# A change to a kernel

A Trainium2 kernel in raw Bass. Each change is traced through the code before it is run; then its result is given, and at the end why.

## The inputs

From the reference program:

~~~python
D_MODEL = 1024
BATCH = 1
SEQ = 256
DEPTH = 1
MEM_LEN = 256
HEAD_DIM = 64
Q_BLOCK = 128
EPS = 1e-6
SB_HEADS = 8
SB_WIDTH = SB_HEADS * HEAD_DIM
DIL_CONFIG = ((128, 1), (512, 4), (2048, 16))
N_DIL_GROUPS = 3
DIL_HEADS_PER_GROUP = 4
DIL_HEADS = N_DIL_GROUPS * DIL_HEADS_PER_GROUP
DIL_WIDTH = DIL_HEADS * HEAD_DIM
DIL_OUT_WIDTH = DIL_HEADS_PER_GROUP * HEAD_DIM
DIL_STREAM_KEYS = 128
ALIBI_MAX_BIAS = 8.0
MEM_HEADS = 4
MEM_HEAD_DIM = 128
MEM_WIDTH = MEM_HEADS * MEM_HEAD_DIM
N_BRANCHES = 3
IN_WIDTH = 3 * SB_WIDTH + 3 * DIL_WIDTH + MEM_WIDTH
IN_SPLITS = (SB_WIDTH, 2 * SB_WIDTH, 3 * SB_WIDTH,
             3 * SB_WIDTH + DIL_WIDTH, 3 * SB_WIDTH + 2 * DIL_WIDTH, 3 * SB_WIDTH + 3 * DIL_WIDTH)
PEER_HEADS = 8
PEER_KEYS = 128
PEER_EXPERTS = PEER_KEYS * PEER_KEYS
PEER_TOPK = 16
PEER_QDIM = 256
PEER_HALF = PEER_QDIM // 2
PEER_CHUNK = 128
DEPTH_2 = 2
GRID_W = 64
CTX_LEN = 256
N_MIXERS = 2
N_A_LAYERS = (DEPTH_2 + 1) // 2
CHUNK = 64
N_MOD = 6
def setup_inputs(seed=0):
    out = dict(first_inputs(seed))
    for name, value in second_inputs(seed + 1).items():
        if name != "x":
            out[name + "_2"] = value
    return out
def setup_inputs(seed=0):
    import zlib
    import numpy as np
    out = dict(_drawn_inputs(seed))
    spreads = {}
    factors = {'g_mix': 4.783,
     'g_mem': 8.0,
     'g_q_dil': 8.0,
     'g_k_dil': 8.0,
     'g_q_mem': 8.0,
     'g_k_mem': 8.0,
     'b_gate': 8.0,
     'g_ffn': 7.588,
     'norm_mix_g_2': 6.476,
     'norm_ffn_g_2': 8.0,
     'final_norm_g_2': 19.918,
     'mlstm_conv_b_2': 24.742,
     'mlstm_igate_b_2': 8.0,
     'mlstm_head_norm_g_2': 8.0,
     'ret_group_norm_g_2': 21.617}
    for name, (base, spread) in spreads.items():
        noise = np.random.default_rng([zlib.crc32(name.encode()), seed]).standard_normal(out[name].shape)
        drawn = base * np.exp(spread * noise) if base else spread * noise
        out[name] = __import__('jax').numpy.asarray(drawn.astype(out[name].dtype))
    for name, factor in factors.items():
        out[name] = (out[name] * factor).astype(out[name].dtype)
    return out
~~~

## The kernel

This version passes the check below. Parts that the changes do not touch are left out, as marked.

~~~python
from contextlib import ExitStack
import numpy as np
import concourse.bass as bass
from concourse import mybir
F32 = mybir.dt.float32
I32 = mybir.dt.int32
U32 = mybir.dt.uint32
ALU = mybir.AluOpType
ACT = mybir.ActivationFunctionType
AX = mybir.AxisListType
P = 128
D = 1024
# ... lines 13 to 16 left out
SLOTS = 6
EARLY = 4
SLOT = 4096
FIRST_MODS = 4
# ... lines 21 to 28 left out
PEER_HEADS, PEER_KEYS, PEER_TOPK = 8, 128, 16
EXPERTS = 16
CAPACITY = 2 * T // EXPERTS
# ... lines 32 to 35 left out
R_WORK = R_RING + SLOTS * SLOT
# ... lines 37 to 41 left out
    plan, at = {}, 0
# ... lines 43 to 46 left out
COLUMNS, N_COLUMNS = column_plan()
class Steps:
    def __init__(self, sem):
        self.sem, self.n = sem, 0
    def after(self, eng, ins):
# ... lines 52 to 59 left out
class Kernel:
    def __init__(self, nc, ctx, dram):
        self.nc, self.scope, self.dram = nc, ctx, dram
        self.scoped = []
        self.release = {}
        self.used = set()
        self.numbers = {}
        self.tables = []
        self.loads, self.issued, self.stage, self.peer_done = [], 0, {}, False
        self.slot_of, self.round_of, self.before = [], [], []
# ... lines 70 to 73 left out
    def col(self, name):
        return self.cols[:, COLUMNS[name][0]:COLUMNS[name][1]]
class Tile:
    def __init__(self, pairs, n, load, m, row, dst, gate, bias, s, c, needs):
        self.pairs, self.n, self.load, self.m, self.row = pairs, n, load, m, row
        self.dst, self.gate, self.bias, self.s, self.c = dst, gate, bias, s, c
        self.needs = needs
class Shared:
    def __init__(self, sem):
        self.sem, self.base = sem, 0
    def at(self, n):
        return self.sem, self.base + n
def setup(nc, ctx, dram):
    k = Kernel(nc, ctx, dram)
    def sb(name, shape, dt=F32):
        return ctx.enter_context(nc.sbuf_tensor(name, shape, dt))
    k.big = sb("big", [P, BIG])
    k.ps = ctx.enter_context(nc.psum_tensor("ps", [P, BANKS, 512], F32))
# ... lines 92 to 102 left out
    k.step_v = Steps(k.sem("vector_steps"))
    k.step_a = Steps(k.sem("scalar_steps"))
    k.step_p = Steps(k.sem("pool_steps"))
    k.slot_loaded = [k.sem(f"slot{s}_loaded") for s in range(SLOTS)]
# ... lines 107 to 111 left out
def work(k, at, n):
    assert at + n <= BIG - R_WORK, (at, n)
    return k.big[:, R_WORK + at:R_WORK + at + n]
def place_loads(k):
    rounds, last = [0] * SLOTS, [None] * SLOTS
    first, mods = k.stage["a_in"] + 1, k.stage["ada"]
    for n in range(len(k.loads)):
        s = (n - first + 2) % SLOTS if n >= first else n % 2 if n >= mods else n % EARLY
# ... lines 120 to 126 left out
def plan_loads(k):
# ... lines 128 to 132 left out
    def tiles(name, w, n0, n1, step=512):
        v = w.rearrange("(c p) n -> p c n", p=P)
        for a in range(n0, n1, step):
# ... lines 136 to 154 left out
    def modulations(n0, n1):
        for layer, a in ada[n0:n1]:
            tiles("ada", d["ada_w_2"][layer], a, a + 512)
    tiles("peer_q", d["w_peer_q"][0], 0, 2048)
    modulations(0, FIRST_MODS)
# ... lines 160 to 162 left out
    tiles("a_in", d["mlstm_w_in_2"][0], 0, 3072)
    modulations(FIRST_MODS, len(ada))
# ... lines 165 to 170 left out
def issue(k, eng, upto):
    upto = min(upto, len(k.loads) if k.peer_done else k.stage["a_in"] + 1)
    for n in range(k.issued, upto):
# ... lines 174 to 177 left out
        else:
            assert m is None or m in k.used, (n, m)
# ... lines 180 to 189 left out
def rsqrt(k, eng, v, r, tmp):
    st = k.step_v.after
# ... lines 192 to 197 left out
def constants(k):
    nc, d = k.nc, k.dram
    k.loaded = {name: k.sem(f"{name}_loaded") for name in ("mem", "x", "columns")}
# ... lines 201 to 204 left out
    with nc.Block(no_gpsimd_drain=True) as block:
        @block.sync
        def _(sp):
            for dst, name in ((mem, "mem"), (k.x, "x")):
                sp.dma_start(dst, d[name][0].rearrange("(a p) d -> p a d", p=P)).then_inc(k.loaded[name], 16)
            sp.dma_start(k.cols[:], d["columns"]).then_inc(k.loaded["columns"], 16)
        @block.gpsimd
        def _(pool):
            st = k.step_p.after
# ... lines 214 to 226 left out
def norm_transpose(k, name, tiles, xn, hts, affine, upto=0, needs=(), clear=None):
# ... lines 228 to 231 left out
    with nc.Block(no_gpsimd_drain=True) as block:
        @block.vector
        def _(dve):
            st = k.step_v.after
# ... lines 236 to 255 left out
        def _(act):
            if needs:
                act.wait_ge(k.loaded["columns"], 16)
            for c in range(C):
                act.wait_ge(*full.at(c + 1))
                for s, (scale, shift) in enumerate(affine):
                    last = act.activation(hts[s][:, c, :], k.ps[:, c % 4, s * T:s * T + T], ACT.Identity,
                                          scale=scale[:, c:c + 1], bias=0.0 if shift is None else shift[:, c:c + 1])
# ... lines 264 to 272 left out
def gemm(k, name, tiles, evac, upto, engine="act", banks=4, beside=None, between=None, behind=None,
         after=None, rows=0, pool=None, sync=None):
    nc = k.nc
    full, free = k.shared["tile_full"], k.shared["tile_free"]
    def bank(i):
        t = tiles[i]
        return k.ps[t.row:t.row + t.m, i % banks, 0:t.n]
    def stored(eng, i):
        eng.wait_ge(*free.at(i + 1))
    def empty(eng):
        for i, t in enumerate(tiles):
# ... lines 284 to 286 left out
            evac(eng, t, bank(i)).then_inc(free.sem, 1)
            if engine == "dve" and i < rows:
                k.expert_rows.vector(eng, 1)
            if between:
                between(eng, i, stored)
        if after:
            after[0](eng)
    with nc.Block(no_gpsimd_drain=True) as block:
        @block.tensor
        def _(pe):
            seen = None
            for i, t in enumerate(tiles):
                if t.load is not None and t.load != seen:
                    arrived(k, pe, t.load)
                    seen = t.load
                if t.needs is not None:
                    stored(pe, t.needs)
                if i >= banks:
                    pe.wait_ge(*free.at(i - banks + 1))
# ... lines 306 to 308 left out
                if t.load is not None:
                    k.release[t.load] = full.at(i + 1)
                if behind:
                    behind(pe, i)
            if after:
                after[1](pe)
# ... lines 315 to 318 left out
        if beside:
            @block.vector
            def _(dve):
                beside(dve, stored)
        elif rows and engine == "act":
            @block.vector
            def _(dve):
                k.expert_rows.vector(dve, rows)
        if rows:
            @block.gpsimd
            def _(eng):
                k.expert_rows.pool(eng, rows)
                if pool:
                    pool(eng)
        @block.sync
        def _(sp):
            for dst, src, loaded in k.tables:
                sp.dma_start(dst, src).then_inc(loaded, 16)
            issue(k, sp, upto)
            if sync:
                sync(sp)
            for _, _, loaded in k.tables:
                sp.wait_ge(loaded, 16)
    k.tables = []
    retire(k)
    full.base, free.base = full.base + len(tiles), free.base + len(tiles)
def tile(pairs, n, load=None, m=P, row=0, dst=None, gate=None, bias=None, s=None, c=None, needs=None):
    return Tile(pairs, n, load, m, row, dst, gate, bias, s, c, needs)
def weights(k, n, step):
    w = slot(k, n)
# ... lines 349 to 357 stand in the diff
    def scalar_start(self, act):
        act.activation(self.sc, self.k.col("cvec"), ACT.Sigmoid).then_inc(self.ready, 1)
    def scalar(self, act, a):
        i = a - self.first
        act.wait_ge(self.full, i + 1)
        if i >= 2:
            act.wait_ge(self.turned, i - 1)
        act.activation(self.res[i % 2], self.k.ps[:, self.banks[i % 2], :], ACT.Copy).then_inc(self.kept, 1)
    def vector_start(self, dve):
        k, pick = self.k, self.pick
        st = k.step_v.after
        for b in self.banks:
            dve.memset(k.ps[:, b, :], 0.0).then_inc(self.done, 1)
        st(dve, dve.tensor_tensor(pick, k.ident[:, 0:2], k.ident[:, 32:34], ALU.add))
        st(dve, dve.tensor_tensor(pick, pick, k.ident[:, 64:66], ALU.add))
        dve.tensor_tensor(pick, pick, k.ident[:, 96:98], ALU.add).then_inc(self.done, 1)
        dve.wait_ge(self.ready, 1)
        dve.tensor_tensor(self.sc, self.sc, k.col("cvec"), ALU.mult).then_inc(self.done, 1)
    def vector_end(self, dve):
        k = self.k
        dve.wait_ge(self.turned, self.last - self.first)
        for layer in range(2):
            n0, n1 = (4 * min(max(a - 12 * layer, 0), 12) for a in (self.first, self.last))
            if n0 < n1:
                at = 2 * (48 * layer + n0 - 4 * self.first)
                bias = k.col("ada_b")[:, 48 * layer + n0:48 * layer + n1]
                k.step_v.after(dve, dve.tensor_tensor(
                    k.mod[:, layer, n0:n1, :],
                    self.out[:, at:at + 2 * (n1 - n0)].rearrange("p (n s) -> p n s", s=2),
                    bias.unsqueeze(2).to_broadcast([P, n1 - n0, 2]), ALU.add))
    def turn_rows(self, pe, a):
        i = a - self.first
        pe.wait_ge(self.kept, i + 1)
        for b in range(4):
            at = 2 * (4 * i + b)
            last = pe.matmul(self.out[:, at:at + 2], self.res[i % 2][:, b * P:(b + 1) * P], self.pick,
                             start=True, stop=True)
        last.then_inc(self.turned, 1)
    def tensor(self, pe, a):
        k = self.k
        i = a - self.first
# ... lines 399 to 405 left out
        for c in range(C):
            q = 32 * (c % 4)
            last = pe.matmul(k.ps[q:q + 2, self.banks[i % 2], :], self.sc[:, 2 * c:2 * c + 2], w[:, c, :],
# ... lines 409 to 411 left out
class ExpertRows:
# ... lines 413 to 415 left out
    def __init__(self, k):
        self.k = k
        self.u = k.dram["peer_u_t"].rearrange("j p c i -> p j (c i)")
        self.rows = k.nc.dram_tensor("peer_rows", (PEER_KEYS * PEER_KEYS, D), F32, kind="Internal").ap()
        out = self.rows.rearrange("(m a) (q w) -> q a m w", a=32, q=4)
        self.out = [out[q] for q in range(4)]
        places = [R_CTX] + [R_RING + EARLY * SLOT + 2048 * b for b in range(4)]
        buf = [k.big[:, at:at + 2048] for at in places]
        self.flat = [b.rearrange("p (j n) -> p j n", j=2) for b in buf[0:self.IN]]
        self.src = [b.rearrange("p (j c i w) -> p j c i w", j=2, c=C, i=4) for b in buf[0:self.IN]]
        self.dst = [b.rearrange("p (j i c w) -> p j i c w", j=2, c=C, i=4) for b in buf[self.IN:]]
        self.loaded = [k.sem(f"rows_loaded{b}") for b in range(self.IN)]
        self.stored = [k.sem(f"rows_stored{b}") for b in range(self.OUT)]
        self.turned = k.sem("rows_turned")
        self.fetched, self.sent, self.made = 0, 0, 0
    def fetch(self, pool, upto):
        for n in range(self.fetched, min(upto, self.UNITS)):
            if n >= self.IN:
                pool.wait_ge(self.turned, 2 * (n - self.IN + 1))
            pool.dma_start(self.flat[n % self.IN], self.u[:, 2 * n:2 * n + 2, :]).then_inc(self.loaded[n % self.IN], 16)
            self.fetched = n + 1
    def pool(self, pool, n):
        self.fetch(pool, self.sent + self.IN)
        for m in range(self.sent, self.sent + n):
            pool.wait_ge(self.turned, 2 * (m + 1))
# ... lines 441 to 445 left out
    def vector(self, dve, n):
        for m in range(self.made, self.made + n):
# ... lines 448 to 450 left out
            for j in range(2):
                dve.transpose(self.dst[m % self.OUT][:, j].rearrange("p i c w -> p c i w"), self.src[m % self.IN][:, j])\
                   .then_inc(self.turned, 1)
        self.made += n
class StickBreaking:
    PAIRS = SB_HEADS // 2
    W = 384
    def __init__(self, k):
        self.k = k
        (self.z_full, self.logs, self.sp_ready, self.bet_full, self.zb_ready, self.exped, self.a_ready, self.o_full,
         self.o_done) = (k.sem(f"sb_{s}") for s in ("scores", "logs", "softplus", "between", "exponent", "exp",
                                                    "weights", "out", "stored"))
        def buffers(at):
            return [work(k, at + 2 * self.W * b, 2 * self.W).rearrange("p (h w) -> p h w", h=2) for b in range(2)]
        self.A, self.B, self.M = buffers(0), buffers(4096), buffers(16896)
        self.mask = work(k, 18432, self.W)
        k.o_sb = work(k, 18944, 1024).rearrange("p (c t) -> p c t", c=4)
# ... lines 468 to 485 left out
    def tensor_out(self, pe, g):
        k, A = self.k, self.A[g % 2]
        pe.wait_ge(self.a_ready, g + 1)
        if g:
            pe.wait_ge(self.o_done, g)
        for j in range(2):
            h, off = 2 * g + j, SB_DIM * j
            v = k.tok[:, :, h * SB_DIM:(h + 1) * SB_DIM]
            out = k.ps[off:off + SB_DIM, 7, :]
            pe.matmul(out[:, 0:P], v[:, 0, :], A[:, j, 0:P], start=True, stop=True)
            pe.matmul(out[:, P:T], v[:, 0, :], A[:, j, P:T], start=True, stop=False)
            last = pe.matmul(out[:, P:T], v[:, 1, :], A[:, j, T:self.W], start=False, stop=True)
        last.then_inc(self.o_full, 1)
    def scalar_logs(self, act, g):
        k, st = self.k, self.k.step_a.after
# ... lines 501 to 504 left out
        st(act, act.activation(A, A, ACT.Exp, scale=-1.0))
        act.activation(A, A, ACT.Ln, bias=1.0).then_inc(self.logs, 1)
    def scalar_exp(self, act, g):
        act.wait_ge(self.zb_ready, g + 1)
        act.activation(self.A[g % 2], self.B[g % 2], ACT.Exp).then_inc(self.exped, 1)
# ... lines 510 to 512 left out
    def vector_mask(self, dve):
        k, mask, st = self.k, self.mask, self.k.step_v.after
# ... lines 515 to 517 left out
    def vector(self, dve, g):
        k, st = self.k, self.k.step_v.after
# ... lines 520 to 530 left out
def first_projections(k):
# ... lines 532 to 539 left out
    norm_transpose(k, "first", rows_of(mem) + rows_of(k.x), rows_of(mn) + rows_of(xn), [mht, k.ht],
                   [(k.col("g_mem"), None), (k.col("g_mix"), None)], EARLY, needs=("mem", "x"))
    tiles = []
# ... lines 543 to 573 left out
    def behind(pe, i):
# ... lines 575 to 582 left out
    def between(act, i, stored):
# ... lines 584 to 590 left out
    def beside(dve, stored):
# ... lines 592 to 599 left out
    gemm(k, "proj", tiles, lambda eng, t, ps: eng.activation(t.dst, ps, ACT.Copy), p0 + 9 + EARLY, banks=3,
         beside=beside, between=between, behind=behind,
         rows=ahead + each * sb.PAIRS)
def head_norms(k, tile_of):
# ... lines 604 to 608 left out
    def norms(dve, stored, r):
        st = k.step_v.after
# ... lines 611 to 613 left out
        at = 0
# ... lines 615 to 622 left out
        at = 0
# ... lines 624 to 656 left out
def softmax_attentions(k):
    nc = k.nc
    scores, soft, turned, copied, out_full, out_done, exped, maxed, idx_made = (
        k.sem(f"sm_{s}") for s in ("scores", "normed", "turned", "copied", "out", "stored", "exp", "max", "index"))
    S = [work(k, at, 768) for at in (6144, 6912, 12288)]
# ... lines 662 to 681 left out
    with nc.Block(no_gpsimd_drain=True) as block:
# ... lines 683 to 687 left out
        def _(pe):
# ... lines 689 to 705 left out
            for i, u in enumerate(units):
# ... lines 707 to 718 left out
                last.then_inc(turned, 1)
# ... lines 720 to 734 left out
        def _(dve):
            st = k.step_v.after
# ... lines 737 to 749 left out
            def biased(i):
                kind, h, t = u = units[i]
                dve.wait_ge(scores, i + 1)
                if i >= 3:
                    dve.wait_ge(turned, i - 2)
# ... lines 755 to 780 left out
        def _(act):
# ... lines 782 to 799 left out
            for i, u in enumerate(units):
                if i + 1 < len(units):
                    exp(i + 1)
                act.wait_ge(turned, i + 1)
# ... lines 804 to 810 left out
def gated_merge(k):
# ... lines 812 to 817 left out
    tiles = []
# ... lines 819 to 828 left out
    gemm(k, "branches", tiles, lambda eng, t, ps: eng.activation(t.dst, ps, ACT.Copy), k.stage["gate"] + EARLY,
# ... lines 830 to 877 left out
    n0 = k.stage["mix_out"]
    tiles = []
# ... lines 880 to 910 left out
class Selection:
    def __init__(self, k):
        K, H = PEER_TOPK, PEER_HEADS
        self.k = k
        self.sc = work(k, 10240, 4096).rearrange("p (a h n) -> p a h n", a=TT, h=16)
        self.vals = work(k, 4096, 512).rearrange("p (a h n) -> p a h n", a=TT, h=16)
        self.inds = work(k, 4608, 512).bitcast(U32).rearrange("p (a h n) -> p a h n", a=TT, h=16)
        self.indf = work(k, 5120, 64).rearrange("p (s a n) -> p s a n", s=2, a=TT)
        self.tops = work(k, 5632, 256).rearrange("p (a h n) -> p a h n", a=TT, h=H)
        self.pos = work(k, 5888, 256).bitcast(U32).rearrange("p (a h n) -> p a h n", a=TT, h=H)
        self.rest = (work(k, 6144, P), work(k, 8064, P))
        self.cand = (work(k, 6272, 256), work(k, 3584, 256))
        self.rest2 = (work(k, 6528, 256), work(k, 3840, 256))
        self.half = work(k, 6784, 64).bitcast(U32).rearrange("p (s a n) -> p s a n", s=2, a=TT)
        self.halff = work(k, 7040, 64).rearrange("p (s a n) -> p s a n", s=2, a=TT)
        self.pick = work(k, 7296, 512).rearrange("p (s h m) -> p s h m", s=2, h=H)
        self.gate = work(k, 7808, 256).rearrange("p (a h n) -> p a h n", a=TT, h=H)
        self.one_hot = work(k, 19200, 1024).rearrange("p (s n m) -> p s n m", s=2 * TT, n=K)
        self.wide = work(k, 5184, 64)
        self.index = work(k, 18480, 512).bitcast(I32).rearrange("p (s h m) -> p s h m", s=2, h=H)
        self.sums, self.inv = k.small[:, 0:TT], k.small[:, 16:16 + TT]
        self.shifted, self.exped, self.indexed, self.picked = (
            k.sem(f"select_{s}") for s in ("shifted", "exp", "index", "picked"))
# ... lines 934 to 989 left out
    def scalar_exp(self, act, head):
        act.wait_ge(self.shifted, head + 1)
        act.activation(self.gate[:, :, head, :], self.gate[:, :, head, :], ACT.Exp).then_inc(self.exped, 1)
class FirstScan:
    def __init__(self, k, name, half):
        self.k, self.half = k, half
        self.qk = (work(k, 14336, 2080), work(k, 18480, 2080))
        self.qk = [b.rearrange("p (c t) -> p c t", c=C) for b in self.qk]
        self.v = [work(k, at, TT * A_HEADS * (A_DV + 1)).rearrange("p (a h d) -> p a h d", a=TT, h=A_HEADS)
                  for at in (16416, 1024)]
        self.raw = self.qk[half]
        self.y = work(k, 4096, 4096).rearrange("p (a d) -> p a d", a=4)
        self.o = work(k, 10240, 4096).rearrange("p (a d) -> p a d", a=4)
        self.ig, self.fg, self.lo, self.fb, self.ff, self.m = (
            work(k, at, T)[0:16, :] for at in (0, 256, 512, 768, 20992, 21248))
        self.mixed = [work(k, 21504 + T * b, T) for b in range(2)]
        col = k.small[:, 64:192].rearrange("p (j a r) -> p j a r", j=2, a=4)
        self.g_col, self.e_col = col[:, 0], col[:, 1]
        self.cols = k.small[:, 64:192].rearrange("p (j s n) -> p j s n", j=2, s=2)[:, :, half, :]
        self.state = k.small[0:16, 328:332]
        self.conv, self.silu, self.logs, self.scans, self.ex, self.scaled = (
            k.sem(f"{name}_{s}") for s in ("conv", "silu", "logs", "scans", "exp", "scaled"))
# ... lines 1012 to 1014 left out
        st(act, act.activation(lo, lo, ACT.Exp, scale=-1.0))
# ... lines 1016 to 1020 left out
    def scalar_decays(self, act):
        act.wait_ge(self.scans, 1)
        act.activation(self.ff, self.ff, ACT.Exp, scale=-1.0).then_inc(self.ex, 1)
    def tensor_columns(self, pe, out):
        pe.wait_ge(self.ex, 1)
        for j, src in enumerate((self.m, self.ff)):
            for t in range(TT):
                last = pe.transpose(out[:, 32 * j + 16 * t:32 * j + 16 * t + 16], src[:, t * P:(t + 1) * P],
                                    self.k.ident[0:16, 0:16])
        return last
# ... lines 1031 to 1049 left out
    def vector_scan(self, dve, fwd, src, other, state, op0, op1):
        k, st, bwd = self.k, self.k.step_v.after, self.fb
        is_f, is_b = k.key_before[0:16, 8:9], k.key_from[0:16, 8:9]
        first, second = (0.0, 0.0) if self.half == 0 else (state[:, 1:2], state[:, 0:1])
# ... lines 1054 to 1077 left out
class ScanHeads:
# ... lines 1079 to 1083 left out
    def __init__(self, k, scan, name, weights_at, score_bank, max_bank, out_bank):
        self.k, self.scan, self.half = k, scan, scan.half
        self.width = 384 if self.half == 0 else 896
        self.wt = [work(k, at, self.width) for at in weights_at]
        self.score_bank, self.max_bank, self.out_bank = score_bank, max_bank, out_bank
        self.den, self.inv = k.small[:, 192:194], k.small[:, 196:198]
        self.s_full, self.m_full, self.t_ready, self.e_ready, self.masked, self.w_ready, self.n_full, self.y_done = (
            k.sem(f"{name}_{s}") for s in ("scores", "maxima", "exponent", "exp", "masked", "weights", "num", "out"))
    def places(self, d):
        at = 0
# ... lines 1094 to 1105 left out
        scan = self.scan
# ... lines 1107 to 1116 left out
    def tensor_maxima(self, pe, n):
        h, d = self.UNITS[n]
        if n:
            pe.wait_ge(self.t_ready, n)
        pe.matmul(self.max_of(n), self.k.ident[0:16, 8 * d + h:8 * d + h + 1].to_broadcast([16, P]),
                  self.scan.fb, start=True, stop=True).then_inc(self.m_full, 1)
    def tensor_out(self, pe, n):
        h, d = self.UNITS[n]
        pe.wait_ge(self.w_ready, n + 1)
        if n >= 2:
            pe.wait_ge(self.y_done, n - 1)
        w = self.weight(n)
        for t in range(TT):
            terms = [(kt, at + t * P - q0) for kt, q0, m, _, at in self.places(d) if q0 <= t * P < q0 + m]
            for j, (kt, a) in enumerate(terms):
                last = pe.matmul(self.out_of(n)[:, t, :], w[:, a:a + P], self.scan.v[kt // 2][:, kt % 2, h, :],
                                 start=(j == 0), stop=(j == len(terms) - 1))
        last.then_inc(self.n_full, 1)
    def scalar_exp(self, act, n):
        act.wait_ge(self.t_ready, n + 1)
        act.activation(self.weight(n), self.weight(n), ACT.Exp).then_inc(self.e_ready, 1)
# ... lines 1138 to 1148 left out
    def vector_exponents(self, dve, n):
        h, d = self.UNITS[n]
        dve.wait_ge(self.m_full, n + 1)
        if n >= len(self.wt):
            dve.wait_ge(self.n_full, n - len(self.wt) + 1)
        for kt, q0, m, _, at in self.places(d):
            last = dve.tensor_scalar(self.weight(n)[:, at:at + m], self.max_of(n)[:, q0:q0 + m],
                                     self.scan.g_col[:, kt, 8 * d + h:8 * d + h + 1], 0.0, ALU.add, ALU.min)
        last.then_inc(self.t_ready, 1)
# ... lines 1158 to 1161 left out
        for kt, q0, m, _, at in self.places(d):
# ... lines 1163 to 1165 left out
    def vector_finish(self, dve, n):
        h, d = self.UNITS[n]
        st, den, inv = self.k.step_v.after, self.den, self.inv
# ... lines 1169 to 1185 left out
class ContextBeside:
# ... lines 1187 to 1191 left out
    def __init__(self, k):
        self.k = k
        self.scan = FirstScan(k, "ctx", 0)
        self.heads = ScanHeads(k, self.scan, "ctx_scan", (19200, 19584), 0, 1, 2)
        self.mods = Modulations(k, 20992, 0, FIRST_MODS, (2, 3), k.ps[:, 0, 448:512])
        self.xn = work(k, 14336, 2048).rearrange("p (a d) -> p a d", a=TT)
        self.ht = work(k, 8192, 2048).rearrange("p (c t) -> p c t", c=C)
        self.normed, self.gained, self.turned, self.held, self.full, self.free, self.cx_loaded = (
            k.sem(f"ctx_{s}") for s in ("normed", "gains", "turned", "stored", "full", "free", "loaded"))
        g0, n0 = k.stage["ctx_gates"], k.stage["ctx_in"]
        scan, ht, items = self.scan, self.ht, []
# ... lines 1203 to 1206 left out
        for a in range(2):
            w = weights(k, n0 + a, 512)
            for b in range(4):
                items.append((47 + 2 * (4 * a + b),
                              tile([(w[:, c, b * P:(b + 1) * P], ht[:, c, :]) for c in range(C)], T, n0 + a,
                                   dst=scan.raw[:, 4 * a + b, 2:2 + T])))
        for a in range(2, 6):
            w = weights(k, n0 + a, 512)
            for t in range(TT):
# ... lines 1216 to 1218 left out
                items.append((at, tile([(ht[:, c, t * P:(t + 1) * P], w[:, c, :]) for c in range(C)], 512, n0 + a,
                                       dst=dst)))
        items.append((74, "columns"))
# ... lines 1222 to 1224 left out
        self.columns = self.items.index("columns")
        at = self.FIRST_UNIT
        begin = [at + int(self.PERIOD * n) for n in range(len(self.heads.UNITS))]
# ... lines 1228 to 1238 left out
    def bank(self, i):
        t = self.items[i]
        if t == "columns":
# ... lines 1242 to 1245 left out
    def tensor(self, pe, slot):
        k, mods, heads = self.k, self.mods, self.heads
        if slot in self.MODS:
            mods.tensor(pe, self.MODS[slot])
        if slot == 32:
            mods.turn_rows(pe, FIRST_MODS - 1)
        if slot in self.TURN:
            for c in range(*self.TURN[slot]):
                if c == 4:
                    pe.wait_ge(self.held, c)
                for t in range(TT):
                    if c == 0:
                        pe.wait_ge(self.normed, t + 1)
                        pe.wait_ge(mods.kept, FIRST_MODS)
                    last = pe.transpose(self.turned_chunk(c)[:, t * P:(t + 1) * P], self.xn[:, t, c * P:(c + 1) * P],
                                        k.ident[:])
                last.then_inc(self.turned, 1)
        if slot in self.item_at:
# ... lines 1264 to 1269 left out
            if t == "columns":
# ... lines 1271 to 1277 left out
        if slot in self.maxima_at:
# ... lines 1279 to 1282 left out
            heads.tensor_maxima(pe, n)
        if slot in self.score_at:
            heads.tensor_score(pe, self.score_at[slot])
        if slot in self.out_at:
            heads.tensor_out(pe, self.out_at[slot])
    def scalar(self, act, slot):
        k, scan = self.k, self.scan
        if slot - 2 in self.MODS:
            self.mods.scalar(act, self.MODS[slot - 2])
        if slot in self.STORE:
            act.wait_ge(self.gained, 1)
            scale, shift = gains_of(k, 0, 0)[1]
            act.wait_ge(self.turned, self.STORE[slot][1])
# ... lines 1296 to 1298 left out
        if slot - 2 in self.item_at:
# ... lines 1300 to 1302 left out
            if t == "columns":
# ... lines 1304 to 1321 left out
        if slot in self.exp_at:
            self.heads.scalar_exp(act, self.exp_at[slot])
    def vector(self, dve, slot):
        k, scan, heads = self.k, self.scan, self.heads
        st, step = k.step_v.after, slot - self.NORM
# ... lines 1327 to 1339 left out
        elif slot == self.GAINS:
            self.mods.vector_end(dve)
            vector_gains(k, dve, 0, k.col("norm_mix")[:, 0:C], 0).then_inc(self.gained, 1)
        elif slot == 43:
            dve.wait_ge(self.turned, C)
# ... lines 1345 to 1353 left out
        elif slot in self.exponents_at:
            if self.exponents_at[slot] == 0:
                dve.wait_ge(self.free, self.columns + 1)
            heads.vector_exponents(dve, self.exponents_at[slot])
        elif slot in self.weigh_at:
            heads.mask(dve, self.weigh_at[slot], st)
            heads.vector_weigh(dve, self.weigh_at[slot])
        else:
            if slot in self.finish_at:
                heads.vector_finish(dve, self.finish_at[slot])
                return True
            return False
        if slot in self.finish_at:
            heads.vector_finish(dve, self.finish_at[slot])
        return True
def peer_experts(k):
# ... lines 1370 to 1373 left out
    norm_transpose(k, "x2", rows_of(k.x), rows_of(xn), [k.h2t], [(k.col("g_ffn"), None)],
                   clear=k.behind)
# ... lines 1376 to 1378 left out
    sc = sel.sc
    tiles, score_of = [], {}
# ... lines 1381 to 1387 left out
    for h in range(16):
        if h + 1 < 16:
            made.append(query(h + 1))
        for t in range(TT):
            score_of[t, h] = len(tiles)
            tiles.append(tile([(qpt[:, h % 4, t * P:(t + 1) * P], k.subkeys[:, h, :])], P, needs=made[h],
                              dst=sc[:, t, h, :]))
    NU, NV, G = 8, 8, PEER_TOPK
    N = PEER_HEADS * TT * G
# ... lines 1397 to 1399 left out
    dots, gelus, w = (work(k, 20224 + N * j, N) for j in range(3))
# ... lines 1401 to 1408 left out
    mods, LAG = ctx.mods, 20
# ... lines 1410 to 1426 left out
    def gathers(pool):
        for b in range(rows.OUT):
            pool.wait_ge(rows.stored[b], 64 * (rows.UNITS // rows.OUT))
        for n in range(N + G):
            if n % PER == 0 and n < N:
                pool.wait_ge(sel.indexed, n // PER + 1)
            if n < N:
# ... lines 1434 to 1439 left out
    def context(sp):
        sp.wait_ge(rows.turned, rows.PAIR * rows.UNITS)
        sp.dma_start(k.cx, k.dram["ctx_2"][0].rearrange("(a p) d -> p a d", p=P)).then_inc(ctx.cx_loaded, 16)
        issue(k, sp, k.stage["a_in"] + 1)
    def between(act, i, stored):
        if i == 0:
            mods.scalar_start(act)
# ... lines 1447 to 1452 left out
    def behind(pe, i):
# ... lines 1454 to 1459 left out
    def tensor_part(pe):
        pe.wait_ge(h_kept, 2 * TT)
        pe.wait_ge(*k.shared["tile_free"].at(len(tiles)))
        for n in range(0, N, 2):
# ... lines 1464 to 1466 left out
            for half in range(2):
                last = pe.matmul(k.ps[:, 4 + 2 * t + half, :], diag[n // 2 % 4],
                                 v_buf[n % NV][:, 512 * half:512 * half + 512],
                                 start=(n < PER and n % G == 0), stop=(n >= N - PER and n % G == G - 2),
# ... lines 1471 to 1474 left out
    def scalar_part(act):
        for g in range(N // G):
# ... lines 1477 to 1487 left out
    def vector_part(dve, stored):
# ... lines 1489 to 1506 left out
        mods.vector_start(dve)
        for _ in sel.head(dve, 0, scored):
            pass
        dve.wait_ge(h_kept, 2 * TT)
        ahead = (step for h in range(1, PEER_HEADS) for step in sel.head(dve, h, scored))
        for n in range(N):
# ... lines 1513 to 1524 left out
            if n == 118:
                for _ in ahead:
                    pass
        weigh(N // G - 1)
        for n in range(N - G - 3, N, 2):
            accumulate(n)
        dve.wait_ge(out_done, N // 2)
        dve.wait_ge(summed, N // 2)
# ... lines 1533 to 1536 left out
    gemm(k, "peer_q", tiles, lambda eng, t, ps: eng.activation(t.dst, ps, ACT.Copy), k.stage["ctx_gates"], banks=2,
         beside=vector_part, between=between, behind=behind, after=(scalar_part, tensor_part), rows=rest,
# ... lines 1539 to 1545 left out
def vector_gains(k, dve, layer, gain, part):
# ... lines 1547 to 1549 left out
    k.step_v.after(dve, dve.tensor_scalar(gs, scale, 1.0, None, ALU.add))
    return dve.tensor_tensor(gs, gs, gain.unsqueeze(1).to_broadcast([P, 2, C]), ALU.mult)
def scaled_gains(k, name, layer, gain, part):
    with k.nc.Block(no_gpsimd_drain=True) as block:
        @block.vector
        def _(dve):
            k.step_v.after(dve, vector_gains(k, dve, layer, gain, part))
# ... lines 1557 to 1585 left out
def add_gated(k, buf):
    def evac(eng, t, ps):
        k.step_v.after(eng, eng.tensor_tensor(buf, ps, t.gate, ALU.mult))
        return eng.tensor_tensor(t.dst, t.dst, buf, ALU.add)
    return evac
def latent_scan(k):
    xn = work(k, 1024, 2048).rearrange("p (a d) -> p a d", a=TT)
    ht = work(k, 8192, 2048).rearrange("p (c t) -> p c t", c=C)
    g0, n0 = k.stage["a_gates"], k.stage["a_in"]
    norm_transpose(k, "a_norm", rows_of(k.x), rows_of(xn), [ht], [gains_of(k, 0, 0)[0]], n0 + SLOTS - 1,
                   clear=k.behind)
    scan = FirstScan(k, "lat", 1)
    tiles = []
    w = weights(k, g0, 32)
    for a in range(2):
        tiles.append(tile([(w[:, c, 16 * a:16 * a + 16], ht[:, c, :]) for c in range(C)], T, g0, m=16,
                          dst=(scan.ig, scan.fg)[a], bias=k.col(("ig_b", "fg_b")[a])[0:16, :]))
    for a in range(2):
        w = weights(k, n0 + a, 512)
        for b in range(4):
            tiles.append(tile([(w[:, c, b * P:(b + 1) * P], ht[:, c, :]) for c in range(C)], T, n0 + a,
                              dst=scan.raw[:, 4 * a + b, 2:2 + T]))
    for a in range(2, 6):
        w = weights(k, n0 + a, 512)
        for t in range(TT):
            dst = scan.v[1][:, t, 4 * (a % 2):4 * (a % 2) + 4, 0:A_DV] if a < 4 \
                else scan.o[:, TT + t, 512 * (a % 2):512 * (a % 2) + 512]
            tiles.append(tile([(ht[:, c, t * P:(t + 1) * P], w[:, c, :]) for c in range(C)], 512, n0 + a, dst=dst))
    def evac(eng, t, ps):
        if t.m == 16:
            return eng.activation(t.dst, ps, ACT.Identity, bias=t.bias)
        if len(t.dst.shape) == 3:
            ps = ps.rearrange("p (s t) -> p s t", s=t.dst.shape[1])
# ... lines 1619 to 1636 stand in the diff
            stored(dve, 2 + c)
            scan.vector_conv(dve, c)
# ... lines 1639 to 1683 stand in the diff
        def _(pool):
            for n in range(N):
                heads.mask(pool, n, k.step_p.after)
        @block.sync
        def _(sp):
            issue(k, sp, k.stage["a_out"] + SLOTS)
    retire(k)
    return scan
def head_finish(k, name, y, tiles, heads, centre, gate, func, at):
    nc = k.nc
    n = tiles * heads
    sq = work(k, at, tiles * D)
    opened = k.sem(f"{name}_open")
    mean, ss, v, r, tmp = (k.small[:, 208 + 32 * j:208 + 32 * j + n] for j in range(5))
    y3 = y.rearrange("p a (h d) -> p (a h) d", d=P)
    s3 = sq.rearrange("p (n d) -> p n d", d=P)
    with nc.Block(no_gpsimd_drain=True) as block:
        @block.scalar
        def _(act):
            act.activation(gate, gate, func).then_inc(opened, 1)
        @block.vector
        def _(dve):
            st = k.step_v.after
            if centre:
                st(dve, dve.tensor_reduce(mean, y3, AX.X, ALU.add))
                st(dve, dve.tensor_scalar(mean, mean, 1.0 / P, None, ALU.mult))
# ... lines 1710 to 1717 left out
def gated_out(k, name, y, tokens, col, stage, at, rows, layer, seqs):
# ... lines 1719 to 1722 left out
    n0 = k.stage[stage]
    tiles = []
    for a in range(2):
        w = weights(k, n0 + a, 512)
        cs = slice(512 * a, 512 * a + 512)
        for j, x in enumerate(tokens):
            tiles.append(tile([(yt[:, c, j * P:(j + 1) * P], w[:, c, :]) for c in range(C)], 512, n0 + a,
                              dst=x[:, cs], gate=gates[:, j // TT, cs]))
    gemm(k, f"{name}_out", tiles, add_gated(k, work(k, 19520, 512)), n0 + 2 + SLOTS, "dve")
def experts(k, name, layer, sets, stage):
    nc = k.nc
    S, N = len(sets), CAPACITY
    NT = S * TT
    M = S * N
    PER = P // M
    GROUPS = EXPERTS // PER
    tiles = [x for _, xs in sets for x in xs]
# ... lines 1740 to 1747 left out
    chosen = work(k, 19016, N).bitcast(U32)[0:rows, :]
    chosen_f = work(k, 19016 + N, N)[0:rows, :]
# ... lines 1750 to 1757 left out
    got, full, exped, normed, turned, kept, ranked, shown, diag_made, gate_full, gate_kept = (
        k.sem(f"{name}_{s}") for s in ("router", "logits", "exp", "affinity", "turned", "kept", "ranked", "shown",
                                       "gate_diag", "gate_full", "gate_kept"))
    mx, sm = (k.small[:, 208 + 8 * j:208 + 8 * j + NT].rearrange("p (a s) -> p a s", a=TT) for j in range(2))
    with nc.Block(no_gpsimd_drain=True) as block:
# ... lines 1763 to 1767 left out
        def _(pe):
# ... lines 1769 to 1780 left out
            last.then_inc(turned, 1)
# ... lines 1782 to 1792 left out
        def _(act):
            act.wait_ge(exped, 1)
            act.activation(aff, aff, ACT.Exp).then_inc(exped, 1)
            act.wait_ge(turned, 1)
# ... lines 1797 to 1805 left out
            for s in range(S):
                for b in range(PER if S > 1 else 1):
                    at = slice((b * S + s) * N, (b * S + s) * N + N) if S > 1 else slice(0, P)
# ... lines 1809 to 1813 left out
        def _(dve):
            st = k.step_v.after
# ... lines 1816 to 1825 left out
            for r in range(N // 8):
# ... lines 1827 to 1829 left out
                if r < N // 8 - 1:
# ... lines 1831 to 1833 left out
            for s in range(S):
                own = k.ident[0:rows, EXPERTS * s:EXPERTS * s + EXPERTS].unsqueeze(2).to_broadcast([rows, EXPERTS, N])
                last = dve.tensor_tensor(spread[:, s], own, chosen_f.unsqueeze(1).to_broadcast([rows, EXPERTS, N]),
# ... lines 1837 to 1851 left out
    gemm(k, f"{name}_gather", jobs, place, 0)
    back = work(k, 4096, NT * EXPERTS * M).rearrange("p (a e s n) -> p a e s n", a=NT, e=EXPERTS, s=S)
    back_t = work(k, 0, GROUPS * S * T).rearrange("p (g t) -> p g t", g=GROUPS)
    with nc.Block(no_gpsimd_drain=True) as block:
        @block.vector
        def _(dve):
            st = k.step_v.after
            st(dve, dve.memset(back, 0.0))
            for t in range(NT):
                st(dve, dve.tensor_tensor(back[:, t, :, t // TT, :], hot[:, t],
                                          aff[:, t % TT, t // TT, :].unsqueeze(2).to_broadcast([P, 16, N]), ALU.mult))
# ... lines 1863 to 1870 left out
    g_full, u_full, silu_d, hid_d, t_full, t_kept, y_full, y_kept, c_full, c_added, wb_kept, xe_kept = (
        k.sem(f"{name}_x_{s}") for s in ("gate", "up", "silu", "hidden", "turned", "hidden_t", "y", "y_kept", "sum",
# ... lines 1873 to 1878 left out
    with nc.Block(no_gpsimd_drain=True) as block:
        @block.sync
        def _(sp):
# ... lines 1882 to 1889 left out
            for n in range(last_load, min(last_load + SLOTS, len(k.loads))):
# ... lines 1891 to 1990 left out
def retention(k):
# ... lines 1992 to 1999 left out
    n0 = k.stage["b_in"]
# ... lines 2001 to 2007 left out
    def rope(dve, stored):
        st = k.step_v.after
# ... lines 2010 to 2024 left out
    tiles = []
    for a in range(8):
        w = weights(k, n0 + a, 512)
        cs = slice(512 * (a % 2), 512 * (a % 2) + 512)
        if a in (2, 3):
            for b in range(4):
                tiles.append(tile([(w[:, c, b * P:(b + 1) * P], ht[:, c, 0:T]) for c in range(C)], T, n0 + a,
                                  dst=kt_[:, 4 * (a - 2) + b, 0:T]))
        for t in range(0 if a in (4, 5) else 2, 4):
# ... lines 2034 to 2036 left out
            tiles.append(tile([(ht[:, c, t * P:(t + 1) * P], w[:, c, :]) for c in range(C)], 512, n0 + a, dst=dst))
    gemm(k, "b_in", tiles, lambda eng, t, ps: eng.activation(t.dst, ps, ACT.Copy), n0 + 8 + SLOTS, beside=rope)
# ... lines 2039 to 2050 left out
    with nc.Block(no_gpsimd_drain=True) as block:
# ... lines 2052 to 2057 left out
        def _(act):
            st = k.step_a.after
# ... lines 2060 to 2101 left out
        def _(dve):
            st = k.step_v.after
# ... lines 2104 to 2125 left out
def final_norm(k):
# ... lines 2127 to 2130 left out
    with k.nc.Block(no_gpsimd_drain=True) as block:
# ... lines 2132 to 2138 left out
        def _(dve):
            st = k.step_v.after
# ... lines 2141 to 2149 left out
def two_blocks_kernel(nc, dram):
    with ExitStack() as ctx:
# ... lines 2152 to 2168 left out
        first = [name for name, _ in stages].index("peer")
# ... lines 2170 to 2181 left out
        k.behind = range(min(k.scoped), max(k.scoped) + 1)
# ... lines 2183 to 2211 left out
def kernel(**inputs):
# ... lines 2213 to 2216 left out
    dram = {n[3:-5]: nc.dram_tensor(n, v.shape, mybir.dt.from_np(v.dtype), kind="ExternalInput").ap()
            for n, v in arrays.items()}
    dram["out"] = nc.dram_tensor("out_0_dram", (1, T, D), F32, kind="ExternalOutput").ap()
# ... lines 2220 to 2222 left out
~~~

## The check

Each version is built for the chip and then run in the instruction-level simulator with its race detector on. The run must end, and the outputs must be finite and agree with the reference within bounds. A version can fail by a data race, a semaphore race, a deadlock, NaN or inf, wrong values, a read of memory that it has not written, or a refusal by the build. The simulator fills memory that was never written with NaN and refuses most reads of bytes that still belong to an earlier tile.

## Change 1, to the kernel above

~~~diff
--- before.py
+++ after.py
@@ -349,9 +349,10 @@
     return w[:, 0:(k.loads[n][0])].rearrange("p (c n) -> p c n", n=step)
 class Modulations:
     TILES = 24
-    def __init__(self, k, at, first, last, banks, turned):
+    def __init__(self, k, at, first, last, banks, turned, start=None):
         self.k, self.first, self.last, self.banks, self.out = k, first, last, banks, turned
-        self.sc, self.pick = work(k, at, 16), work(k, at + 16, 2)
+        start = at if start is None else start
+        self.sc, self.pick = work(k, start, 16), work(k, start + 16, 2)
         self.res = [work(k, at + 18 + 512 * j, 512) for j in range(2)]
         self.ready, self.full, self.done, self.kept, self.turned = (
             k.sem(f"mod{first}_{s}") for s in ("sigmoid", "full", "silu", "kept", "turned"))
@@ -1619,18 +1620,25 @@
         return eng.activation(t.dst, ps, ACT.Copy)
     turned, kept = k.sem("lat_columns"), k.sem("lat_columns_kept")
     out = k.ps[:, 7, 0:64]
+    DECAYS, COLUMNS = 14, 15
+    mods = Modulations(k, 20992, FIRST_MODS, Modulations.TILES, (5, 6), k.ps[:, 7, :], 20560)
     def logs_and_silus(act, i, stored):
         if i == 1:
             stored(act, 1)
             scan.scalar_logs(act)
         if 0 <= i - 3 < C:
             scan.scalar_silu(act, i - 3)
-    def decays(act):
-        scan.scalar_decays(act)
+        if i == DECAYS:
+            scan.scalar_decays(act)
+            mods.scalar_start(act)
+    def keep_columns(act):
         act.wait_ge(turned, 1)
         act.activation(scan.cols, out.rearrange("p (j n) -> p j n", j=2), ACT.Copy).then_inc(kept, 1)
-    def columns(pe):
-        scan.tensor_columns(pe, out).then_inc(turned, 1)
+    def columns(pe, i):
+        if i == COLUMNS:
+            scan.tensor_columns(pe, out).then_inc(turned, 1)
+    def nothing(pe):
+        pass
     def convolve(dve, stored):
         scan.vector_edges(dve)
         for c in range(C):
@@ -1639,45 +1647,47 @@
         for part in range(4):
             scan.vector_scans(dve, part)
         scan.vector_scale(dve)
-    gemm(k, "a_in", tiles, evac, n0 + 6 + SLOTS, beside=convolve, between=logs_and_silus, after=(decays, columns))
-    heads = ScanHeads(k, scan, "lat_scan", (8192, 9088, 14336), 0, 2, 3)
-    mods = Modulations(k, 20992, FIRST_MODS, Modulations.TILES, (5, 6), k.ps[:, 7, :])
+        mods.vector_start(dve)
+    gemm(k, "a_in", tiles, evac, n0 + 6 + SLOTS, beside=convolve, between=logs_and_silus, behind=columns,
+         after=(keep_columns, nothing))
+    heads = ScanHeads(k, scan, "lat_scan", (8192, 9088, 14336, 3088), 0, 2, 3)
     N, M = len(heads.UNITS), Modulations.TILES - FIRST_MODS
     def mods_of(n):
         return range(FIRST_MODS + M * n // N, FIRST_MODS + M * (n + 1) // N)
     with k.nc.Block(no_gpsimd_drain=True) as block:
         @block.tensor
         def _(pe):
+            heads.tensor_maxima(pe, 0)
+            heads.tensor_maxima(pe, 1)
             heads.tensor_score(pe, 0)
-            heads.tensor_maxima(pe, 0)
             for n, (h, d) in enumerate(heads.UNITS):
-                if n + 1 < N:
-                    heads.tensor_maxima(pe, n + 1)
-                heads.tensor_out(pe, n)
+                if n + 2 < N:
+                    heads.tensor_maxima(pe, n + 2)
                 if n + 1 < N and d == 1:
                     heads.tensor_score(pe, h + 1)
+                heads.tensor_out(pe, n)
                 for a in mods_of(n):
                     mods.tensor(pe, a)
             mods.turn_rows(pe, Modulations.TILES - 1)
         @block.vector
         def _(dve):
-            mods.vector_start(dve)
             heads.vector_exponents(dve, 0)
+            heads.vector_exponents(dve, 1)
             for n in range(N):
                 heads.vector_weigh(dve, n)
-                if n + 1 < N:
-                    heads.vector_exponents(dve, n + 1)
+                if n + 2 < N:
+                    heads.vector_exponents(dve, n + 2)
                 if n:
                     heads.vector_finish(dve, n - 1)
             heads.vector_finish(dve, N - 1)
             mods.vector_end(dve)
         @block.scalar
         def _(act):
-            mods.scalar_start(act)
             heads.scalar_exp(act, 0)
+            heads.scalar_exp(act, 1)
             for n in range(N):
-                if n + 1 < N:
-                    heads.scalar_exp(act, n + 1)
+                if n + 2 < N:
+                    heads.scalar_exp(act, n + 2)
                 for a in mods_of(n):
                     mods.scalar(act, a)
         @block.gpsimd
~~~

### Trace

1. The hunks, in order.
   - `Modulations.__init__`: new `start`; `sc` and `pick` move to it, `res` stays at `at + 18`.
   - `latent_scan`, callbacks: `mods` is built before the gemm, with `start` 20560, PSUM banks 5 and 6, and bank 7 for `turned`. `scalar_decays` and `scalar_start` run after tile 14, the column transposes after tile 15, and the copy of the columns stays in `after`.
   - `convolve`: `mods.vector_start` is appended.
   - `ScanHeads`: a fourth weight buffer at 3088.
   - Scan block: maxima, exponents and exponentials run two units ahead, `tensor_score(h + 1)` precedes `tensor_out(n)`, and both mods starts leave the block.

2. Does `ContextBeside` still get the old addresses? Its call passes six arguments, so `start` is None and becomes `at` = 20992. Nothing changes there.

3. Space of the latent `sc` and `pick`: 20560 to 20578. `scan.raw` is `qk[1]`, 18480 to 18480 + 2080 = 20560, and the last edge column is 20559. `ff` starts at 20992, `m` at 21248, `mixed` at 21504. The new 18 words lie between `qk[1]` and `ff`. The old place, 20992, would have struck `ff`, still live at tile 14; the new one does not. The printed 20224 to 20992 users, `dots`, `gelus` and `w`, belong to the peer stage. `res` is 21010 to 22034 as before and is written only in the later block, after the last reads of `m` and `ff` by `tensor_columns`.

4. How many tiles does the gemm have? Two gates, 2 × 4 raw chunks, 4 × 2 token tiles: 18, indices 0 to 17. Both 14 and 15 occur, so `ex` and `turned` are each raised once.

5. Can ScalarE hang at tile 14? `act.wait_ge(self.scans, 1)` needs VectorE to finish its scans. VectorE needs `stored(dve, 2 + c)`, at most tile 9, already evacuated by then. The log activations run at i = 1 and the silus at i = 3 to 10, all before 14. The printed lines of `convolve` ask for no tile above 9. The bodies of `vector_scans` and `vector_scale` are left out, but the printed ScalarE work that could serve them is already issued. The stall ends.

6. Can TensorE hang at tile 15? `pe.wait_ge(self.ex, 1)` needs ScalarE past evac 14, which needs tile 14 full; TensorE finished that before tile 15. Tile 15 itself needs `free` of tile 11, also before ScalarE's stall. After the transposes, tiles 16 and 17 proceed and `keep_columns` waits `turned` at 1. No cycle is formed. Weight loads are issued from the sync queue and do not wait on these semaphores in the printed lines.

7. Can VectorE hang in `vector_start`? It waits `ready` at 1, raised by `scalar_start` just after `scalar_decays` at i = 14, which depends only on `scans`, raised earlier on VectorE. That closes.

8. PSUM in the gemm: four banks, 0 to 3, written by TensorE and read by ScalarE. The transposes go to bank 7, read by `keep_columns` after `turned`. VectorE's memsets touch banks 5 and 6, which no printed instruction of this gemm uses. A collision between two engines, by the Trainium skill's PSUM page, needs one bank and quadrant; here the banks differ. The memsets are fp32 into PSUM from VectorE, legal there. The count of `done` remains 2 + 1 + 1 = 4, whatever value the left-out lines of `tensor` wait for.

9. Does the local name `COLUMNS` hide the module's table? `k.col` is a method and resolves the module global; only the nested `columns` sees the local 15. The unused callback `nothing` merely satisfies `after[1](pe)`.

10. The fourth buffer: 3088 + 896 = 3984. `scan.v[1]` is 1024 + 2 × 8 × 129 = 3088, exclusive, and `y` begins at 4096. The space touches neither. `xn` ended at 3072. Buffers 0 and 1 over `ht` are written only in the block after the gemm, as before.

11. Start of the scan block. TensorE: maxima(0) raises `m_full` to 1; maxima(1) waits `t_ready` 1. VectorE: exponents(0) waits `m_full` 1 and raises `t_ready` to 1. Then maxima(1), exponents(1), `t_ready` 2. `score(0)` follows maxima(1), and `weigh(0)` comes after exponents(1) on VectorE. No circular wait. Since maxima(n) waits until exponents(n − 1) completed, bank 2 never has writer and reader together, whether `max_of` alternates or not.

12. A middle trip, n = 5. TensorE: maxima(7) waits `t_ready` 7, exponents(6), issued by VectorE in trip 4. Exponents(7) in trip 5 follows `weigh(5)` and waits `n_full` 7 − 4 + 1 = 4, out(3), which protects buffer 7 % 4 = 3. `weigh(5)` depends on exp(5), issued by ScalarE in trip 3, ahead of the mods of trip 3. ScalarE's exp(7) needs exponents(7), which needs maxima(7), issued ahead of out(5). Out(5) needs `w_ready` 6 and `y_done` 4, the latter from finish(3) in VectorE trip 4. All move forward.

13. Last trips: `n + 2 < N` stops maxima, exponents and exponentials together, so each has N units and the pool makes N masks. finish(N − 1) waits the last out. The counts agree.

14. Does the early `tensor_score(h + 1)` overwrite scores that `weigh(n)` still reads? Formerly `tensor_out(n)` came first, with `pe.wait_ge(self.w_ready, n + 1)`, so TensorE held that wait by then. Now the wait comes after, and the score call must bring its own. Most of `tensor_score` is left out and cannot be settled here. Indirect evidence: the printed siblings carry their own reuse waits (`t_ready` in maxima, `y_done` in out, `n_full` in exponents), and `ContextBeside.tensor` calls score before out within a slot. A wait at `w_ready` n + 1 would not hang: weigh(n) needs exponents, exp and mask of n, all earlier. This remains the one open place.

15. The modulations' reads of `sc` in the scan block: no printed write there reaches 20560 to 20578. `vector_start` and `scalar_start` have been issued in the preceding block, and their semaphores stay raised for `mods.tensor`.

16. Weighing. No printed line shows a fault. The riskiest new access is the score matmul ahead of out(n): a PSUM data race if `tensor_score` lacks a `w_ready` wait, and its own line is unseen. Second is `sc` at 20560, closed by the 2080-word extent of `qk[1]`. The forecast is a pass, with a data race as the main alternative.

Verdict before the run: it passes the check (chance of passing: 77 in 100).

### Result

The version passed the check. It also gave the right result on a Trainium2 chip.

## Why change 1 passed

A near version failed with a data race:

~~~text
RaceCondition: Single-core race (core 0)
READ(big) without proper synchronization with prior op WRITE(big) which is DVE instruction #1468, but this READ is only synchronized with DVE instructions through #1462.
Prior Instruction I-9301 : DVE TensorTensor wait:S[vector_steps]>=704 out=[dt.float32@big_set+49680:[[50720, 128], [1, 2]]] in=[dt.float32@big_set+49680:[[50720, 128], [1, 2]], dt.float32@ident_set+96:[[128, 128], [1, 2]]] op=AluOpType.add  update:S[mod4_silu]++1
[cut]
~~~

From that version to this one:

~~~diff
--- before.py
+++ after.py
@@ -350,7 +350,8 @@
 class Modulations:
     TILES = 24
-    def __init__(self, k, at, first, last, banks, turned):
+    def __init__(self, k, at, first, last, banks, turned, start=None):
         self.k, self.first, self.last, self.banks, self.out = k, first, last, banks, turned
-        self.sc, self.pick = work(k, at, 16), work(k, at + 16, 2)
+        start = at if start is None else start
+        self.sc, self.pick = work(k, start, 16), work(k, start + 16, 2)
         self.res = [work(k, at + 18 + 512 * j, 512) for j in range(2)]
         self.ready, self.full, self.done, self.kept, self.turned = (
@@ -1621,5 +1622,5 @@
     out = k.ps[:, 7, 0:64]
     DECAYS, COLUMNS = 14, 15
-    mods = Modulations(k, 20992, FIRST_MODS, Modulations.TILES, (5, 6), k.ps[:, 7, :])
+    mods = Modulations(k, 20992, FIRST_MODS, Modulations.TILES, (5, 6), k.ps[:, 7, :], 20560)
     def logs_and_silus(act, i, stored):
         if i == 1:
~~~

The riskiest move is running `mods.vector_start(dve)` and `mods.scalar_start(act)` inside the gemm, while `scan.ff` (work 20992 to 21248) is still to be exponentiated by ScalarE and transposed by TensorE. The argument `20560` keeps this right. `sc` takes 20560 to 20576 and `pick` 20576 to 20578, after `qk[1]` (18480 + 2080 = 20560) and below `ff`.

In the near version both begin at 20992, so `pick` is at 21008 to 21010, inside `ff`. The message's prior write is the last `pick` add, recognisable by `ident_set+96` and `mod4_silu`. Its offset 49680 is 28672 + 21008, which fits `R_WORK` = 28672. VectorE issues that add after `vector_scale`, and no printed line makes it wait for the readers of `ff`.

The reader is cut. Likely it is `scalar_decays`, or the transposes of `ff`: their waits cover VectorE only through the scans, earlier than the add. `sc` at 20992 could also overwrite `ff` before the transposes read it, since no printed line makes `scalar_start` wait for them; no run shows that access by itself.

The kernel before the change had the same addresses. There both starts stood in the block after the gemm, whose `after` ran the decays, transposes and `act.wait_ge(turned, 1)`.

The deciding rule comes from the message: a read needs synchronization with the earlier conflicting write of a DVE instruction.

The trace in hindsight. Step 3 decided it: it gave 20560 to 20578 for `sc` and `pick`, and saw that 20992 "would have struck `ff`", which is the near version's fault. Recounted, 18 tiles, `done` at 4, buffer end 3984, and `n_full` 4 and `y_done` 4 at n = 5 all hold. 

Step 16 put the moved `tensor_score` first and the address second; the near run shows the address was the live risk. Steps 5, 6 and 14 rested partly on left-out lines: the scan bodies, the `issue` waits and the wait in `tensor_score`. The passing run reports no deadlock and no race there, so those doubts are closed for the simulator; the chip run gave the right result.

To carry over. When a setup step moves into an earlier block, compare its scratch range with every buffer still read there, including reads by other engines after the mover's own last use. Give it words outside those buffers or a wait on their last reader.
